# A change to a kernel

A Trainium2 kernel in raw Bass. Each change is traced through the code before it is run; then its result is given, and at the end why.

## The inputs

From the reference program:

~~~python
D_MODEL = 1024
BATCH = 1
SEQ = 256
DEPTH = 2
GRID_W = 64
CTX_LEN = 256
HEAD_DIM = 64
ATT_WIDTH = D_MODEL // 2
ML_WIDTH = D_MODEL // 4
POOL_WIDTH = D_MODEL - ATT_WIDTH - ML_WIDTH
MIX_WIDTH = ATT_WIDTH + ML_WIDTH + POOL_WIDTH
ATT_HEADS = ATT_WIDTH // HEAD_DIM
ATT_KV_HEADS = ATT_HEADS // 4
KV_WIDTH = ATT_KV_HEADS * HEAD_DIM
ML_HEADS = ML_WIDTH // HEAD_DIM
POOL_WINDOWS = (2, 4, 8, 16)
POOL_GROUPS = len(POOL_WINDOWS)
POOL_GROUP_DIM = POOL_WIDTH // POOL_GROUPS
N_GATES = 4 * ML_HEADS
IN_SPLITS = (ATT_WIDTH, KV_WIDTH, KV_WIDTH, ML_WIDTH, ML_WIDTH, ML_WIDTH, ML_WIDTH, N_GATES, POOL_WIDTH)
IN_WIDTH = sum(IN_SPLITS)
IN_OFFSETS = tuple(int(o) for o in np.cumsum(IN_SPLITS)[:-1])
D_FF = -(-8 * D_MODEL // (3 * 256)) * 256
Q_BLOCK = 128
CHUNK = 128
ROPE_THETA = 10000.0
EPS = 1e-6
F32 = jnp.float32
DEPTH_2 = 1
NORM_EPS = 1e-6
D_FF_2 = 2816
ATTN_HEAD_DIM = 64
ATTN_HEADS_PER_GROUP = 4
ATTN_GROUPS = ((128, 1), (512, 4), (2048, 16))
def setup_inputs(seed=0):
    out = dict(first_inputs(seed))
    for name, value in second_inputs(seed + 1).items():
        if name != "x":
            out[name + "_2"] = value
    return out
def setup_inputs(seed=0):
    import zlib
    import numpy as np
    out = dict(_drawn_inputs(seed))
    spreads = {}
    factors = {'q_norm': 8.0,
     'k_norm': 8.0,
     'ml_norm': 7.679,
     'gate_bias_2': 4.885,
     'rwkv_w2_2': 8.0,
     'rwkv_a0_2': 4.299,
     'rwkv_a2_2': 4.651,
     'rwkv_k_k_2': 5.367,
     'rwkv_k_a_2': 3.812,
     'rwkv_ln_w_2': 4.188,
     'rwkv_ln_b_2': 8.0,
     'ffn2_norm_2': 3.095}
    for name, (base, spread) in spreads.items():
        noise = np.random.default_rng([zlib.crc32(name.encode()), seed]).standard_normal(out[name].shape)
        drawn = base * np.exp(spread * noise) if base else spread * noise
        out[name] = jnp.asarray(drawn.astype(out[name].dtype))
    for name, factor in factors.items():
        out[name] = (out[name] * factor).astype(out[name].dtype)
    return out
~~~

## The kernel

This version passes the check below. Parts that the changes do not touch are left out, as marked.

~~~python
from contextlib import ExitStack
import numpy as np
import concourse.bass as bass
from concourse import mybir
F32 = mybir.dt.float32
F32R = mybir.dt.float32r
ALU = mybir.AluOpType
ACT = mybir.ActivationFunctionType
AX = mybir.AxisListType.X
P = 128
D = 1024
KT = D // P
T = 256
TA = 2 * T
HD = 64
DEPTH = 2
FF = 2816
FT = FF // P
ADA_UNITS, ADA_COLS = 24, 256
ADA_FIRST = 2 * D // ADA_COLS
# ... lines 21 to 30 left out
RING = 3
W_SLOTS = 3
AQ, MQ, MO, MK, AK, FM_TILES = 0, 4, 6, 8, 10, 11
MV, MG, AV, PP, TM = 0, 260, 276, 404, 660
TMA, TMB = 272, TM - AV
# ... lines 36 to 83 left out
        lo, hi = np.maximum(t - w // 2, 0), np.minimum(t + w // 2, T)
# ... lines 85 to 116 left out
CONSTS = constant_table()
COMMON = ("ident", "ones", "blockones", "fold")
# ... lines 119 to 125 left out
CONST_N = COMMON_N + max(ONE_N + COND_N, TWO_N)
# ... lines 127 to 131 left out
PAR_AT, PAR_N = column_map([(f"{n}{l}", k) for l in range(DEPTH) for n, k in PAR1] + PAR2)
# ... lines 133 to 141 left out
for _l in range(DEPTH):
# ... lines 143 to 164 left out
    for tt, (lo, hi) in ((0, a), (1, a), (0, b), (1, b), (2, a), (3, a), (2, b), (3, b)):
# ... lines 166 to 179 left out
UNITS, FIRST_OF_KIND = [], {}
# ... lines 181 to 184 left out
        FIRST_OF_KIND[name] = _count[kind]
    UNITS.append((name, i, COLUMNS[name][i], kind, _count[kind]))
    _count[kind] += 1
def load_all(name):
    for i in range(len(COLUMNS[name])):
        load_next(name, i)
ADA_STEPS = 13
# ... lines 192 to 201 stand in the diff
        for _x, (_p, _i) in enumerate(FILL_UNITS):
            if fill_split_step(_l, _x) == _n:
                load_next(f"{_p}{_l}", _i)
        if _l == 0 and 0 <= _n < ADA_STEPS:
            load_next("ada0", ADA_FIRST + _n)
# ... lines 207 to 209 left out
        for _i in range(_f):
# ... lines 211 to 217 left out
        for _i in range(len(COLUMNS[f"down{_l}_{_x}"])):
# ... lines 219 to 223 left out
for _n, _, _ in PHASES[[n for n, _, _ in PHASES].index("up2_0"):]:
    load_all(_n)
SPLIT_UNITS = [u for u, x in enumerate(UNITS) if x[3] == "split"]
RAW_UNITS = [u for u, x in enumerate(UNITS) if x[3] == "raw"]
GROUPS, FIRST_GROUP = [], {}
def groups(name, n, banks, act, dve, at=None):
    FIRST_GROUP[name] = len(GROUPS)
    for x in range(n):
        bank = (GROUPS[-1][0] + GROUPS[-1][1]) % 4 if GROUPS else 0
# ... lines 233 to 240 left out
for _l in range(DEPTH):
    groups(f"tma{_l}", 1, 4, 1, 1)
    for _i, (_tile, _full) in enumerate(FM_ORDER[:FILL_FROM]):
# ... lines 244 to 249 left out
for _i in range(6):
# ... lines 251 to 268 left out
for _u in SPLIT_UNITS:
    _n, _i = UNITS[_u][:2]
# ... lines 271 to 282 left out
    elif _n[:2] == "fm":
        _l = int(_n[2])
        _end = max(fill_group(_l, x) for x, p in enumerate(FILL[_l]) if p[:2] == ("fm", _i))
    elif _n[:3] == "tmb":
        _l = int(_n[3])
# ... lines 288 to 297 left out
for _s, _u in enumerate(SPLIT_UNITS):
    _n, _i = UNITS[_u][:2]
# ... lines 300 to 308 left out
NORMS = [(0, TA), (0, TA), (0, TA), (T, T)] + [(T, T)] * 5
LATE = {4: 5, 7: 7}
# ... lines 311 to 317 stand in the diff
    def __init__(self, eng, sem):
        self.eng, self.sem, self.n = eng, sem, 0
# ... lines 320 to 323 left out
def build(nc, dram, out):
    ctx = ExitStack()
    with ctx:
        def sb(name, *shape):
            return ctx.enter_context(nc.sbuf_tensor(name, [P, *shape], F32))
        def sem(name):
            return ctx.enter_context(nc.semaphore(name))
        xT = sb("xT", KT, TA)
# ... lines 332 to 337 left out
        const = sb("const", CONST_N)
        par = sb("par", PAR_N)
        mod = [sb(f"mod{x}", 48, 2) for x in range(DEPTH)]
        scl = [sb(f"scl{x}", 2, KT, 2) for x in range(DEPTH)]
        eps_col = sb("eps_col", 8)
        late_gain, late_root = sb("late_gain", KT), sb("late_root", KT)
        root_col = sb("root_col", 8)
# ... lines 345 to 348 left out
        H_IN = TM_AT + 4 * TM
# ... lines 350 to 365 left out
        h_in = over("h_in", H_IN, [KT, 2, TA])
# ... lines 367 to 380 left out
        ps = ctx.enter_context(nc.psum_tensor("ps", [P, 8, 512], F32))
        def K(name):
            at, n = CONST_AT[name]
            return const[:, at:at + n]
        def C(name, j=0, n=1, rows=slice(0, P)):
            at, _ = PAR_AT[name]
            return par[rows, at + j:at + j + n]
# ... lines 388 to 395 left out
        square = a(3 * TA).rearrange("p (b t) -> p b t", b=3)
        rstd = a(TA)
        stage_buf = a(2 * TA).rearrange("p (b n) -> p b n", b=2)
        proj = work[:, PROJ:TM_AT].rearrange("p (m t) -> p m t", t=TA)
        tm = work[:, TM_AT:H_IN].rearrange("p (k c) -> p k c", c=TM)
        par_in, const_in, first_in, x_in, second_in, lora2_in = (sem(f"{x}_in") for x in ("par", "const", "first", "x", "second", "lora2"))
        loaded = [sem(f"loaded{j}") for j in range(RING)]
        raw_done, unit_done = sem("raw_done"), sem("unit_done")
        w_high, w_low = sem("w_high"), sem("w_low")
        group_done, act_emptied, dve_emptied = sem("group_done"), sem("act_emptied"), sem("dve_emptied")
        chains = {e: sem(f"{e}_chain") for e in ("act", "dve", "pool")}
        stored = sem("stored")
        links = {}
        def link(ins):
            links["dve"](ins)
        def alink(ins):
            links["act"](ins)
        def load_unit(sp, u):
            name, i, cols, _, _ = UNITS[u]
            if GATES_AT <= u < GATES_AT + RING:
                sp.wait_ge(gates_done, (2 * KT - 2, 2 * KT - 2, 2 * KT)[u - GATES_AT])
            elif u >= RING:
                _, _, _, kind, x = UNITS[u - RING]
                if kind == "raw":
                    sp.wait_ge(raw_done, x + 1)
                else:
                    sp.wait_ge(w_low, x + 1)
            sp.dma_start(ring[:, u % RING, 0:cols], dram[f"w_{name}"][i, :, 0:cols]).then_inc(loaded[u % RING], 16)
# ... lines 424 to 428 left out
        def load_gate(sp, j):
            if j < 4:
                sp.wait_ge(w_low, UNITS[GATES_AT - (3, 3, 1, 1)[j]][4] + 1)
            else:
                sp.wait_ge(gates_done, j - 3)
            sp.dma_start(gate_raw[j % 4], dram["w_gates"][j]).then_inc(gate_in[j % 4], 16)
# ... lines 435 to 457 left out
        def act_split(act, upto):
            while split_upto["act"] < min(upto, len(SPLIT_UNITS)):
                s = split_upto["act"]
                u = SPLIT_UNITS[s]
                cols = UNITS[u][2]
                act.wait_ge(loaded[u % RING], 16 * (u // RING + 1))
                if HAD[s] is not None:
                    kind, count = RELEASE[HAD[s]]
                    act.wait_ge(group_done if kind == "group" else unit_done, count)
                act.activation(slots[SLOT[s]][:, 0, 0:cols], ring[:, u % RING, 0:cols], ACT.Copy).then_inc(w_high, 1)
                split_upto["act"] += 1
        def dve_split(dve, upto):
            while split_upto["dve"] < min(upto, len(SPLIT_UNITS)):
                s = split_upto["dve"]
                u = SPLIT_UNITS[s]
                cols = UNITS[u][2]
                dve.wait_ge(w_high, s + 1)
                dve.tensor_tensor(slots[SLOT[s]][:, 1, 0:cols], ring[:, u % RING, 0:cols], slots[SLOT[s]][:, 0, 0:cols],
                                  ALU.subtract).then_inc(w_low, 1)
                split_upto["dve"] += 1
        def pe_weights(pe, s):
            pe.wait_ge(w_low, s + 1)
        def pe_group(pe, g):
            if (b := BEFORE[g]) is not None:
                if ACT_EMPTIED[b]:
                    pe.wait_ge(act_emptied, ACT_EMPTIED[b])
                if DVE_EMPTIED[b]:
                    pe.wait_ge(dve_emptied, DVE_EMPTIED[b])
            return GROUPS[g][0]
# ... lines 487 to 490 left out
        def token_tile(pe, o, s, at, cols, high, low, first, final):
            pe.matmul(o, high, slots[SLOT[s]][:, 0, at:at + cols], start=first, stop=False)
            pe.matmul(o, high, slots[SLOT[s]][:, 1, at:at + cols], start=False, stop=False)
            return pe.matmul(o, low, slots[SLOT[s]][:, 0, at:at + cols], start=False, stop=final)
        def pe_residual(pe, phase, h, c0, n, kt, norm=None, order=None, first=0, late=None):
            s0, g0 = FIRST_OF_KIND[phase], FIRST_GROUP[phase]
# ... lines 497 to 520 left out
        def dve_residual(dve, phase, c0, n, gates, norm=None):
            s0, g0 = FIRST_OF_KIND[phase], FIRST_GROUP[phase]
# ... lines 523 to 543 left out
        def act_residual(act, phase, c0, n, norm=None):
            s0, g0 = FIRST_OF_KIND[phase], FIRST_GROUP[phase]
            kt = FFN_PARTS[int(phase[4])][int(phase[6])] if phase[:4] == "down" else KT
            for m in range(KT):
                if m < KT - 1 or norm is None:
                    act_split(act, s0 + ((m + 1) * kt - 1) // TPU + 1 + AHEAD)
                if norm is not None:
# ... lines 551 to 556 left out
                    if norm in UNSCALED:
                        act.activation(h_lat[:, m, 0, :], xT[:, m, T:TA], ACT.Copy, scale=gain_of(norm, m)).then_inc(h_high, 1)
            if norm is not None:
                act_split(act, s0 + (KT * kt - 1) // TPU + 1 + AHEAD + (norm == 6))
        norm_sq, norm_add, norm_sum, norm_rt, norm_x = (sem(f"norm_{x}") for x in ("sq", "add", "sum", "rt", "x"))
        h_high, h_low = sem("h_high"), sem("h_low")
        x_ready = sem("x_ready")
        def act_square(act, r, m):
            c0, n = NORMS[r]
            if r and m == 0:
                act.wait_ge(norm_sum, SUMS_DONE[r - 1])
            elif m >= 3 and r == 0:
                act.wait_ge(first_add, m - 2)
            elif m >= 3:
                act.wait_ge(norm_add, ADDS * (SUMS[r] - 1) + m - 2)
            at = square_at(r, m)
            ins = act.activation(square[:, at, 0:n], xT[:, m, c0:c0 + n], ACT.Square, scale=1.0 / 32)
            if r == 4:
                ins = act.activation(square[:, at, T:TA], xT[:, m, T:TA], ACT.Square, scale=late_root[:, m:m + 1])
            ins.then_inc(norm_sq, 1)
# ... lines 577 to 580 left out
        def pool_sums(pool, r):
            n = norm_width(r)
            for m in range(1, KT - 1):
# ... lines 584 to 586 left out
                pool.tensor_tensor(square[:, 0, 0:n], square[:, 0, 0:n], square[:, square_at(r, m), 0:n], ALU.add).then_inc(norm_add, 1)
        first_add = sem("first_add")
        def dve_first_sums(dve):
            for m in range(1, KT):
                dve.wait_ge(norm_sq, m + 1)
# ... lines 592 to 611 stand in the diff
                                   start=(at == 0 and tt == 0), stop=(at > 0), skip_group_check=True)
            mm.then_inc(norm_sum, 1)
            if r == 1:
                pe_ada_fold(pe, ADA_GAP)
        def pe_spread(pe, r):
            tiles = NORMS[r][1] // P
            pe.wait_ge(norm_rc, COLUMN_NORMS.index(r) + 1)
            for tt in range(tiles):
                mm = pe.matmul(ps[:, 4 + tt // 2, tt * P:(tt + 1) * P], root_col[:, tt:tt + 1].broadcast_to([P, P]), K("ident"),
                               start=True, stop=True)
                if tt % 2:
                    mm.then_inc(norm_bc, 1)
# ... lines 624 to 634 stand in the diff
            pe.matmul(ps[:, 5, 0:n], K("ones"), square[:, 0, 0:n], start=True, stop=False)
            pe.wait_ge(norm_sq, KT * SUMS[r] + KT)
            pe.matmul(ps[:, 5, 0:n], K("ones"), square[:, square_at(r, KT - 1), 0:n], start=False, stop=True).then_inc(norm_sum, 1)
        def act_root_ready(act):
            act.activation(eps_col[:, 2:3], eps_col[:, 0:1], ACT.Sqrt)
        def act_root(act, r):
            _, n = NORMS[r]
            act.wait_ge(norm_sum, SUMS_DONE[r])
            root, width = (root_col, n // P) if r in COLUMN_NORMS else (rstd, n)
            act.activation(root[:, 0:width], ps[:, 5, 0:width], ACT.Sqrt, bias=eps_col[:, 0:1]).then_inc(norm_rt, 1)
        root_row = sem("root_row")
        def act_root_row(act):
            act.wait_ge(norm_bc, SPREAD[6] + 1)
            act.activation(rstd[:, 0:T], ps[:, 4, 0:T], ACT.Copy).then_inc(root_row, 1)
        def norm_pieces(r):
            return [(s * T, s * T + T) for s in range(NORMS[r][1] // T)]
# ... lines 651 to 654 left out
        def dve_norm(dve, r, dst, scale, low=None, before=None):
            c0, n = NORMS[r]
            dve.wait_ge(norm_rt, SUMS[r] + 1)
            if r in COLUMN_NORMS:
                roots = [ps[:, 4 + lo // T, lo:hi] for lo, hi in norm_pieces(r)]
                dve.reciprocal(root_col[:, 0:n // P], root_col[:, 0:n // P]).then_inc(norm_rc, 1)
            else:
                roots = [rstd[:, lo:hi] for lo, hi in norm_pieces(r)]
                link(dve.reciprocal(rstd[:, 0:n], rstd[:, 0:n]))
            if before is not None:
                before()
            if r == 6:
                roots = [rstd[:, 0:T]]
                dve.wait_ge(root_row, 1)
            per = n // T
            def low_part(m):
                h, shift = low
                for x, (lo, hi) in enumerate(norm_pieces(r)):
                    dve.wait_ge(h_high, H_DONE[r] + m * per + x + 1)
                    src, high, o = dst(m, lo, hi), h[:, m, 0, lo:hi], h[:, m, 1, lo:hi]
                    if shift is None:
                        ins = dve.tensor_tensor(o, src, high, ALU.subtract)
# ... lines 677 to 683 stand in the diff
                        if m == 0 and r in COLUMN_NORMS:
                            dve.wait_ge(norm_bc, SPREAD[r] + x + 1)
                        dve.scalar_tensor_tensor(out=dst(m, lo, hi), in0=xT[:, m, c0 + lo:c0 + hi], scalar=scale(m, x),
                                                 in1=roots[x], op0=ALU.mult, op1=ALU.mult).then_inc(norm_x, 1)
                if first is not None and m == 0:
                    dve_split(dve, first + 1)
                    low_part(0)
                elif m >= 1 and low is not None and (first is None or m > 1):
                    low_part(m - 1)
                if first is not None and m == 2:
                    dve_split(dve, first + 2)
        def act_high(act, r, src, h, shift):
            for m in range(KT):
                for x, (lo, hi) in enumerate(norm_pieces(r)):
                    act.wait_ge(norm_x, NORM_X[r] + m * (NORMS[r][1] // T) + x + 1)
                    if shift is None:
                        ins = act.activation(h[:, m, 0, lo:hi], src(m, lo, hi), ACT.Copy)
# ... lines 701 to 708 stand in the diff
            return late_gain[:, m:m + 1] if norm == 4 else C("mix_norm" if norm == 6 else "ffn2_norm", m)
        def dve_late_gains(dve):
            dve.tensor_tensor(late_gain[:, :], C("final_norm", 0, KT), C("ffn1_norm", 0, KT), ALU.mult)
            link(dve.tensor_scalar(late_root[:, :], C("final_norm", 0, KT), 1.0 / 32, None, ALU.mult))
        def dve_late_low(dve, norm, m):
            dve.wait_ge(h_high, H_DONE[UNSCALED[norm]] + m + 1)
            dve.scalar_tensor_tensor(out=h_lat[:, m, 1, :], in0=xT[:, m, T:TA], scalar=gain_of(norm, m), in1=h_lat[:, m, 0, :],
                                     op0=ALU.mult, op1=ALU.subtract).then_inc(h_low, 1)
        late_v, late_rt, up_scaled = sem("late_v"), sem("late_rt"), sem("up_scaled")
        def act_late_root(act, norm):
            if norm == 4:
                act.wait_ge(norm_sum, SUMS_DONE[4])
                act.activation(rstd[:, T:TA], ps[:, 5, 0:T], ACT.Sqrt, bias=eps_col[:, 0:1])
                act.activation(square[:, 0, 0:T], ps[:, 5, 0:T], ACT.Identity, scale=EPS, bias=eps_col[:, 3:4]).then_inc(norm_rt, 1)
# ... lines 723 to 726 left out
        def dve_late_root(dve, norm):
            dve.wait_ge(norm_rt, SUMS[norm] + 1)
            if norm == 4:
                dve.tensor_tensor(rstd[:, 0:T], ps[:, 5, T:TA], square[:, 0, 0:T], ALU.add).then_inc(late_v, 1)
# ... lines 731 to 736 left out
        def pe_h_tile(pe, r, k):
            pe.wait_ge(h_low, H_DONE[r] + (k + 1) * (NORMS[r][1] // T))
        def scaled_in(m, lo, hi):
            return proj[:, m, lo:hi]
# ... lines 741 to 755 left out
        def pe_ffn(pe, r, norm, next_norm):
            hidden, h, n, c0 = ffn_operands(r)
            for x, f in enumerate(FFN_PARTS[r]):
                up = f"up{r}_{x}"
                for i in range(f):
# ... lines 761 to 775 left out
                    if r == 1 and i == 0:
                        pe_weights(pe, s + 1)
                        second = pe_group(pe, g + 1)
# ... lines 779 to 833 left out
        def dve_ffn(dve, r, gates, next_norm):
            hidden, _, n, c0 = ffn_operands(r)
            for x, f in enumerate(FFN_PARTS[r]):
                up = f"up{r}_{x}"
                for i in range(f):
# ... lines 839 to 854 left out
                    dve.tensor_tensor(hidden[:, i, 1, :], t, hidden[:, i, 0, :], ALU.subtract).then_inc(h_gated, 1)
# ... lines 856 to 858 left out
        cond_ready, ada_rows, ada_cols = (sem(f"ada_{x}") for x in ("cond", "rows", "cols"))
        ADA_FOLD = 256
        ADA_GAP = ADA_FIRST + ADA_STEPS
        ADA_GAP_BANKS = (7, 6, 7)
        FIRST_SUM = 5
        def ada_products(pe, x, bank):
            w = raw_unit(pe, x)
            for k in range(KT):
                g = k % 4
                mm = pe.matmul(ps[32 * g:32 * g + 32, bank, 0:ADA_COLS], cond[:, k, :], w[:, k * ADA_COLS:(k + 1) * ADA_COLS],
                               start=(k < 4), stop=(k >= 4), tile_position=(0, 32 * g), skip_group_check=True)
            mm.then_inc(raw_done, 1)
        def ada_row(x):
            return (stage_buf if x < ADA_UNITS else square)[:, x % 2, 0:ADA_COLS]
        def ada_fold(pe, x, i):
            for m in range(2):
                at = ADA_FOLD + 4 * i + 2 * m
                mm = pe.matmul(ps[:, 7, at:at + 2], ada_row(x)[:, m * P:(m + 1) * P], K("fold")[:, 0:2], start=True, stop=True)
            return mm
        def take_ada(act, x, bank):
            act.wait_ge(raw_done, x + 1)
            act.activation(ada_row(x), ps[:, bank, 0:ADA_COLS], ACT.Copy).then_inc(ada_rows, 1)
# ... lines 881 to 916 stand in the diff
            if x in (ADA_GAP - 1, ADA_UNITS - 1, ADA_UNITS + ADA_FIRST - 1):
                mm.then_inc(ada_cols, 1)
# ... lines 919 to 933 left out
        def pool_ada(pool):
# ... lines 935 to 937 left out
            pool.wait_ge(h_low, H_DONE[1] + PIECES[1])
            for n in range(2 * units):
# ... lines 940 to 950 left out
                pool.tensor_tensor(p_sum[:, x % 2, :], w[:, 0:ADA_COLS], w[:, ADA_COLS:2 * ADA_COLS], ALU.add).then_inc(p_acc, 1)
# ... lines 952 to 964 left out
        def dve_mod(dve, layer, first):
            lo, hi = (0, ADA_TILES) if first else (ADA_TILES, 48 if layer else 2 * ADA_GAP)
            at = ADA_FOLD
            link(dve.tensor_tensor(mod[layer][:, lo:hi, :], ps[:, 7, at + 2 * lo:at + 2 * hi].rearrange("p (m s) -> p m s", s=2),
                                   C(f"b_ada{layer}", lo, hi - lo).unsqueeze(2).broadcast_to([P, hi - lo, 2]), ALU.add))
            part, i, name = (1, 0, "norm_mix") if first else (4, 1, "norm_ffn")
            link(dve.scalar_tensor_tensor(out=scl[layer][:, i], in0=mod[layer][:, part * KT:(part + 1) * KT, :], scalar=1.0,
                                          in1=C(f"{name}{layer}", 0, 8).unsqueeze(2).broadcast_to([P, KT, 2]),
                                          op0=ALU.add, op1=ALU.mult))
# ... lines 974 to 980 stand in the diff
        def unit_tokens(layer, full):
            return (0, TA) if full or layer < DEPTH - 1 else (T, T)
        def fm_out(layer, i, m):
# ... lines 984 to 1004 stand in the diff
                pe_group(pe, FIRST_GROUP[f"fm{layer}_{i}"])
                pe_weights(pe, s)
                for m in range(2):
                    for k in range(KT):
                        mm = weight_tile(pe, fm_out(layer, i, m), s, (m * KT + k) * P, P, h_in[:, k, 0, c0:c0 + n],
# ... lines 1010 to 1012 left out
                mm.then_inc(group_done, 1)
# ... lines 1014 to 1037 left out
        def evacuate_project(eng, copy, mine, split, layer, me, gate_rows):
            s0, g = FIRST_OF_KIND[f"fm{layer}"], FIRST_GROUP[f"tma{layer}"]
# ... lines 1040 to 1065 left out
        def pe_fill(pe, layer, x):
# ... lines 1067 to 1072 left out
            for k in range(k0, k1):
# ... lines 1074 to 1077 left out
                else:
                    tok = slice(m * P, (m + 1) * P)
# ... lines 1080 to 1145 left out
                act.wait_ge(qk_ss, QK_SUMS[layer])
            return act.activation(qk_sq[:, 0:n], src, ACT.Square, scale=0.125)
# ... lines 1148 to 1154 stand in the diff
            act.activation(qk_scale[:, 4], sums[:, 4], ACT.Sqrt, bias=eps_col[:, 0:1]).then_inc(qk_rt, 1)
        def dve_rot_gain(dve, layer):
            for x, name in enumerate(("q_norm", "k_norm")):
                ins = dve.tensor_scalar(rot_gain[x], K("rot1"), C(f"{name}{layer}"), None, ALU.mult)
            link(ins)
        def dve_qk_tile(dve, layer, step):
# ... lines 1161 to 1168 left out
            dve.tensor_tensor(a, a, t, ALU.add).then_inc(qk_r, 1)
        def dve_qk_scales(dve, layer):
# ... lines 1171 to 1174 left out
            dve.tensor_copy(key_rows, qk_scale[:, 4].rearrange("p t b -> p (t b)").unsqueeze(2).broadcast_to([P, 8, HD])).then_inc(qk_kb, 1)
# ... lines 1176 to 1195 left out
        def pe_attention(pe, layer):
# ... lines 1197 to 1200 left out
            for i in range(n + 2):
# ... lines 1202 to 1210 left out
                if i == 1:
                    pe_readout(pe, layer)
# ... lines 1213 to 1220 stand in the diff
                    if p >= 2:
                        pe.wait_ge(at_out, base // 2 + p - 1)
                    for s in range(nk // P):
                        for b in range(2):
                            mm = pe.matmul(ps[64 * b:64 * b + 64, p % 2, 0:P], tm[:, s, AV + 64 * b:AV + 64 * b + 64],
                                           probsT[(2 * p + b) % 4][:, s * P:(s + 1) * P], start=(s == 0), stop=(s == nk // P - 1),
                                           skip_group_check=True)
                            if s == nk // P - 1:
                                mm.then_inc(at_o, 1)
                if 1 <= i <= n:
                    for x in (2 * i - 2, 2 * i - 1):
                        pe.wait_ge(at_p, base + x + 1)
                        if x >= 2:
                            pe.wait_ge(at_pt, base + x - 1)
# ... lines 1235 to 1241 stand in the diff
            n = len(units)
            for i in range(n + 5):
# ... lines 1244 to 1247 left out
                if i < n:
# ... lines 1249 to 1252 left out
                    act.activation(probs[i % 4][:, 0:nk], ps[:, score_bank(i), 0:nk], ACT.Exp, scale=qk_scale[:, j, qt, b:b + 1],
                                   bias=at_small[:, 1, i:i + 1], accum_out=at_small[:, 2, i:i + 1]).then_inc(at_exp, 1)
# ... lines 1255 to 1297 left out
        def pe_pool_means(pe, layer):
            last = FIRST_GROUP[f"out{layer}"] - 1
            pe.wait_ge(act_emptied, ACT_EMPTIED[last])
            for seg in pool_segments(layer):
                for g in range(4):
                    b = 64 * (g % 2)
                    for s in range(2):
                        mm = pe.matmul(ps[b:b + 64, seg, (g // 2) * T:(g // 2 + 1) * T],
                                       tm[:, 2 * seg + s, PP + 64 * g:PP + 64 * g + 64],
                                       K("band")[:, (s * 4 + g) * T:(s * 4 + g + 1) * T], start=(s == 0), stop=(s == 1),
                                       skip_group_check=True)
# ... lines 1309 to 1390 left out
        def pe_mlstm(pe, layer):
# ... lines 1392 to 1402 left out
            def sums(h):
# ... lines 1404 to 1412 left out
                                           vones[:, s, h, :], start=(s == src[0]), stop=(s == src[-1]))
                mm.then_inc(ml_num, 1)
# ... lines 1415 to 1425 stand in the diff
                hh = 4 * layer + h
                b = 64 * (h % 2)
# ... lines 1428 to 1562 left out
        def dve_mlstm(dve, layer):
# ... lines 1564 to 1577 left out
            def outputs(h):
                hh = 4 * layer + h
                dve.wait_ge(ml_num, hh + 1)
                both = ps[:, 2:4, 0:260].rearrange("p d (t c) -> p d t c", c=65)[:, :, t0:4]
# ... lines 1582 to 1623 left out
            dve.tensor_tensor(hsum[:, t0:4], hnum[:, 0, t0:4], hnum[:, 1, t0:4], ALU.add).then_inc(ml_hsum, 1)
# ... lines 1625 to 1630 left out
            dve.wait_ge(ml_rt, layer + 1)
            link(dve.reciprocal(hss[:, 1, 0:nn], hss[:, 1, 0:nn]))
# ... lines 1633 to 1639 stand in the diff
        def dve_readout(dve, layer):
            c0, _ = unit_tokens(layer, False)
# ... lines 1642 to 1692 left out
        def pe_qkv(pe):
            s0, g0 = FIRST_OF_KIND["qk"], FIRST_GROUP["qk"]
# ... lines 1695 to 1715 left out
            for c in range(2):
                bank = pe_group(pe, FIRST_GROUP["v"] + c)
                for k in range(KT):
# ... lines 1719 to 1721 left out
                    for tt in range(2):
                        tok = slice(tt * P, (tt + 1) * P)
# ... lines 1724 to 1856 left out
        def act_dilated(act, step):
            if step < len(S_UNITS):
# ... lines 1859 to 1862 left out
                act.activation(s_probs[step % 2][:, 0:w], s_masked[:, 0:w], ACT.Exp, scale=0.125,
                               bias=s_small[:, 1, step:step + 1], accum_out=s_small[:, 2, step:step + 1]).then_inc(at_exp, 1)
# ... lines 1865 to 1910 left out
        def act_second(act):
            first = FIRST_OF_KIND["rkv"]
# ... lines 1913 to 2550 left out
        def pe_rwkv_out(pe):
            s0, g0 = FIRST_OF_KIND["rwkv_out"], FIRST_GROUP["rwkv_out"]
# ... lines 2553 to 2575 left out
        def dve_attn_up(dve, i):
            g = FIRST_GROUP["attn_up"] + i
            dve.wait_ge(gate_taken, 2 * RW_GROUPS)
            dve.wait_ge(group_done, g + 1)
            dve.tensor_tensor(ya[:, 2 * i:2 * i + 2, :], two(ps[:, GROUPS[g][0], :]), gate_out[0][:, 2 * i:2 * i + 2, :], ALU.mult)\
                .then_inc(dve_emptied, 1)
        def dve_merge(dve):
            dve_attn_up(dve, 2)
            dve_attn_up(dve, 3)
            for i in range(4):
                g = FIRST_GROUP["rwkv_out"] + i
                dve.wait_ge(group_done, g + 1)
# ... lines 2588 to 2590 left out
                dve.tensor_tensor(y, y, ya[:, 2 * i:2 * i + 2, :], ALU.add).then_inc(mg_sum, 1)
# ... lines 2592 to 2601 left out
        def scale_of(layer, i, both):
            return lambda m, x: scl[layer][:, i, m, (x if both else 1):(x if both else 1) + 1]
        def shift_of(layer, part, both):
            return lambda m, x: mod[layer][:, part * KT + m, (x if both else 1):(x if both else 1) + 1]
        def plain(name):
            return lambda m, x: C(name, m)
        OUT_ORDER = [4, 5, 6, 7, 0, 1, 2, 3]
# ... lines 2609 to 2615 stand in the diff
                pe_mlstm(pe, layer)
                pe_attention(pe, layer)
# ... lines 2618 to 2621 left out
            pe_second(pe)
            pe_rwkv(pe)
# ... lines 2624 to 2645 stand in the diff
                act_residual(act, f"out{layer}", c0, n, norm=2 * layer + 1)
                act_root(act, 2 * layer + 1)
                if layer == 0:
                    act_high(act, 1, scaled_both, h_both, shift_of(0, 3, True))
# ... lines 2650 to 2652 left out
            act.dma_start(const[:, COMMON_N:COMMON_N + TWO_N], dram["const2"]).then_inc(second_in, 16)
# ... lines 2654 to 2665 left out
        def _(dve):
            links["dve"] = Chain(dve, chains["dve"])
            dve.memset(eps_col[:, 0:1], EPS)
# ... lines 2669 to 2685 stand in the diff
                dve_residual(dve, f"out{layer}", c0, n, gate_of(layer, 2))
                if layer == 0:
                    dve_norm(dve, 1, scaled_both, scale_of(0, 1, True), (h_both, shift_of(0, 3, True)))
# ... lines 2689 to 2704 left out
        def _(pool):
            links["pool"] = Chain(pool, chains["pool"])
            pool.wait_ge(first_in, 16)
# ... lines 2708 to 2714 left out
            pool.wait_ge(second_in, 16)
# ... lines 2716 to 2718 left out
            pool_sums(pool, 8)
        @block.sync
# ... lines 2721 to 2731 stand in the diff
                        load_gate(sp, j)
                load_unit(sp, u)
            for m in range(0, KT, 4):
                sp.wait_ge(norm_x, NORM_X[8] + m + 4)
                sp.dma_start(out[:, m:m + 4, :], h2[:, m:m + 4, :]).then_inc(stored, 16)
            sp.wait_ge(stored, 32)
# ... lines 2738 to 2751 left out
def layout(i):
# ... lines 2753 to 2785 left out
    par = np.zeros((P, PAR_N), np.float32)
# ... lines 2787 to 2810 left out
    const = np.concatenate([CONSTS[k] for k in COMMON + BLOCK1], 1)
    const2 = np.concatenate([CONSTS[k] for k in BLOCK2], 1)
    lora2 = np.concatenate([wa2, g2[:P], g2b], 1)
    return {"par": par, "const": const, "const2": const2, "lora2": lora2, "x": x, **{f"w_{k}": v for k, v in w.items()}}
def kernel(**inputs):
# ... lines 2816 to 2818 left out
    arrays, dram = {}, {}
    for name, a in layout(inputs).items():
        arrays[f"{name}_dram"] = a = np.ascontiguousarray(a, dtype=np.float32)
        dram[name] = nc.dram_tensor(f"{name}_dram", a.shape, F32, kind="ExternalInput").ap()
# ... lines 2823 to 2827 left out
~~~

## The check

Each version is built for the chip and then run in the instruction-level simulator with its race detector on. The run must end, and the outputs must be finite and agree with the reference within bounds. A version can fail by a data race, a semaphore race, a deadlock, NaN or inf, wrong values, a read of memory that it has not written, or a refusal by the build. The simulator fills memory that was never written with NaN and refuses most reads of bytes that still belong to an earlier tile.

## Change 1, to the kernel above

~~~diff
--- before.py
+++ after.py
@@ -192,10 +192,13 @@
 ADA_TILES_1 = 20
 def ada_at_tile(t):
     return range(min(ADA_FIRST, t * ADA_FIRST // ADA_TILES_1), min(ADA_FIRST, (t + 1) * ADA_FIRST // ADA_TILES_1))
-for _i in range(ADA_FIRST):
+ADA_ORDER = [_part * KT // 2 + _j for _j in range(KT // 2) for _part in range(2)]
+load_all("tma0")
+for _i in ADA_ORDER:
     load_next("ada0", _i)
 for _l in range(DEPTH):
-    load_all(f"tma{_l}")
+    if _l:
+        load_all(f"tma{_l}")
     for _i in range(FILL_FROM):
         load_next(f"fm{_l}", _i)
     for _n in range(-1, STEPS):
@@ -311,7 +314,7 @@
 UNSCALED = {**LATE, 6: "six"}
 SUMS = [0, 1, 2, 3, 4, None, 5, 6, 7]
 ADDS = KT - 2
-COLUMN_NORMS = [1, 2, 3, 6, 8]
+COLUMN_NORMS = [0, 1, 2, 3, 6, 8]
 SPREAD = [sum(NORMS[x][1] // T for x in COLUMN_NORMS if x < r) for r in range(len(NORMS))]
 SUMS_DONE = [sum(x is not None for x in SUMS[:r + 1]) for r in range(len(SUMS))]
 class Chain:
@@ -592,20 +595,12 @@
                 if m >= 2:
                     dve.wait_ge(first_add, m - 1)
                 dve.tensor_tensor(square[:, 0, :], square[:, 0, :], square[:, square_at(0, m), :], ALU.add).then_inc(first_add, 1)
-        def pe_first_sum(pe):
-            pe.wait_ge(first_add, KT - 1)
-            pe.matmul(ps[:, 5, :], K("ones"), square[:, 0, :], start=True, stop=True).then_inc(norm_sum, 1)
         norm_rc, norm_bc = sem("norm_rc"), sem("norm_bc")
-        def pe_idle(pe, n, bank):
-            for _ in range(n):
-                pe.matmul(ps[:, bank, 0:P], K("ident"), K("ident"), start=True, stop=True)
         def pe_column_sums(pe, r):
             tiles = NORMS[r][1] // P
             pe.wait_ge(norm_add, ADDS * SUMS[r])
             for at in (0, square_at(r, KT - 1)):
                 if at:
-                    if r in (2, 3):
-                        pe_idle(pe, 6, 6)
                     pe.wait_ge(norm_sq, KT * SUMS[r] + KT)
                 for tt in range(tiles):
                     mm = pe.matmul(ps[:, 5, tt:tt + 1], square[:, at, tt * P:(tt + 1) * P], K("ones")[:, 0:1],
@@ -624,11 +619,7 @@
         def pe_square_sums(pe, r):
             if r in COLUMN_NORMS:
                 pe_column_sums(pe, r)
-                if r in (2, 3):
-                    pe_idle(pe, 4, 6)
                 pe_spread(pe, r)
-                if r in (2, 3):
-                    pe_idle(pe, 14, 6)
                 return
             n = norm_width(r)
             pe.wait_ge(norm_add, ADDS * SUMS[r])
@@ -677,7 +668,7 @@
                     else:
                         ins = dve.scalar_tensor_tensor(out=o, in0=src, scalar=shift(m, x), in1=high, op0=ALU.add, op1=ALU.subtract)
                     ins.then_inc(h_low, 1)
-            first = FIRST_OF_KIND[f"tma{r // 2}"] if r in (0, 2) else None
+            first = FIRST_OF_KIND["tma1"] if r == 2 else None
             for m in range(KT + 1):
                 if m < KT:
                     for x, (lo, hi) in enumerate(norm_pieces(r)):
@@ -701,8 +692,6 @@
                     else:
                         ins = act.activation(h[:, m, 0, lo:hi], src(m, lo, hi), ACT.Identity, bias=shift(m, x))
                     ins.then_inc(h_high, 1)
-                if r == 0 and m == 0:
-                    act_split(act, FIRST_OF_KIND["tma0"] + 2)
                 if r == 1 and 1 <= m + 1 < len(ADA_GAP_BANKS):
                     take_ada(act, ADA_GAP + m + 1, ADA_GAP_BANKS[m + 1])
         def gain_of(norm, m):
@@ -881,36 +870,91 @@
         def pe_warm(pe, n):
             for _ in range(n):
                 pe.matmul(ps[:, 0, 0:COND_N], const[:, cond_at:cond_at + P], const[:, cond_at:cond_at + COND_N], start=True, stop=True)
-        def pe_ada(pe):
+        ada_pair = sem("ada_pair")
+        first_shift, first_scale = (mod[0][:, part * KT:(part + 1) * KT, :] for part in range(2))
+        def pe_first_unit(pe, x):
+            ada_products(pe, x, 6)
+        def pe_first_fold(pe, x):
+            pe.wait_ge(ada_rows, x + 1)
+            mm = ada_fold(pe, x, ADA_ORDER[x])
+            if x % 2:
+                mm.then_inc(ada_pair, 1)
+        def pe_first_norm(pe):
+            pe.wait_ge(first_add, KT - 1)
+            for tt in range(TA // P):
+                mm = pe.matmul(ps[:, 5, tt:tt + 1], square[:, 0, tt * P:(tt + 1) * P], K("ones")[:, 0:1],
+                               start=(tt == 0), stop=True, skip_group_check=True)
+            mm.then_inc(norm_sum, 1)
+            pe_spread(pe, 0)
+        def pe_first(pe):
             pe.wait_ge(cond_ready, 2)
             pe_warm(pe, 3)
-            for x in range(ADA_FIRST + 1):
-                if x < ADA_FIRST:
-                    if x >= 2:
-                        pe.wait_ge(ada_rows, x - 1)
-                    ada_products(pe, x, 4 + 2 * (x % 2))
-                if x == 0:
-                    pe.wait_ge(const_in, 16)
-                else:
-                    pe.wait_ge(ada_rows, x)
-                    mm = ada_fold(pe, x - 1, x - 1)
-                    if x == ADA_FIRST:
-                        mm.then_inc(ada_cols, 1)
-                if x < ADA_FIRST - 1:
-                    pe_warm(pe, 9 if x == RING - 1 else 1)
-                if x == FIRST_SUM:
-                    pe_first_sum(pe)
-        def act_ada(act):
-            for x in range(ADA_FIRST):
-                if x == RING:
-                    act.wait_ge(x_in, 16)
-                for m in {RING: range(4), RING + 1: range(4, KT)}.get(x, ()):
-                    act_square(act, 0, m)
-                if x == RING + 1:
-                    act_root_ready(act)
-                if x == FIRST_SUM + 1:
-                    act_root(act, 0)
-                take_ada(act, x, 4 + 2 * (x % 2))
+            pe.wait_ge(const_in, 16)
+            pe_warm(pe, 14)
+            pe_first_unit(pe, 0)
+            pe_first_fold(pe, 0)
+            pe_first_unit(pe, 1)
+            pe_first_fold(pe, 1)
+            pe_first_norm(pe)
+            bank = pe_group(pe, FIRST_GROUP["tma0"])
+            for j in range(1, KT // 2):
+                pe_first_unit(pe, 2 * j)
+                pe_tma_rows(pe, 0, bank, 2 * j - 2)
+                pe_first_fold(pe, 2 * j)
+                pe_first_unit(pe, 2 * j + 1)
+                pe_tma_rows(pe, 0, bank, 2 * j - 1)
+                pe_first_fold(pe, 2 * j + 1)
+            pe_tma_rows(pe, 0, bank, KT - 2)
+            pe_tma_rows(pe, 0, bank, KT - 1)
+        def act_first(act):
+            act_root_ready(act)
+            act_split(act, 2)
+            for m in range(KT):
+                act.wait_ge(x_in, 16 if m < KT // 2 else 32)
+                act_square(act, 0, m)
+            take_ada(act, 0, 6)
+            act_root(act, 0)
+            take_ada(act, 1, 6)
+            for j in range(KT // 2):
+                act_first_high(act, 2 * j)
+                if j < KT // 2 - 1:
+                    take_ada(act, 2 * j + 2, 6)
+                act_first_high(act, 2 * j + 1)
+                if j < KT // 2 - 1:
+                    take_ada(act, 2 * j + 3, 6)
+                if j == KT // 2 - 2:
+                    act_split(act, FIRST_OF_KIND["fm0"] + 1)
+        def act_first_high(act, m):
+            for x, (lo, hi) in enumerate(norm_pieces(0)):
+                act.wait_ge(norm_x, 2 * m + x + 1)
+                act.activation(h_in[:, m, 0, lo:hi], scaled_in(m, lo, hi), ACT.Identity, bias=first_shift[:, m, x:x + 1])\
+                    .then_inc(h_high, 1)
+        def dve_first(dve):
+            dve_split(dve, 2)
+            dve_first_sums(dve)
+            dve.wait_ge(norm_rt, 1)
+            dve.reciprocal(root_col[:, 0:TA // P], root_col[:, 0:TA // P]).then_inc(norm_rc, 1)
+            for j in range(KT // 2):
+                pair = slice(2 * j, 2 * j + 2)
+                dve.wait_ge(ada_pair, j + 1)
+                both = lambda v: v.rearrange("p (a m) s -> p a m s", a=2)[:, :, pair, :]
+                sums = ps[:, 7, ADA_FOLD:ADA_FOLD + 4 * KT].rearrange("p (m s) -> p m s", s=2)
+                link(dve.tensor_tensor(both(mod[0][:, 0:2 * KT, :]), both(sums),
+                                       both(C("b_ada0", 0, 2 * KT).unsqueeze(2).broadcast_to([P, 2 * KT, 2])), ALU.add))
+                link(dve.scalar_tensor_tensor(out=scl[0][:, 0, pair, :], in0=first_scale[:, pair, :], scalar=1.0,
+                                              in1=C("norm_mix0", 2 * j, 2).unsqueeze(2).broadcast_to([P, 2, 2]),
+                                              op0=ALU.add, op1=ALU.mult))
+                for m in (2 * j, 2 * j + 1):
+                    for x, (lo, hi) in enumerate(norm_pieces(0)):
+                        if m == 0:
+                            dve.wait_ge(norm_bc, x + 1)
+                        dve.scalar_tensor_tensor(out=scaled_in(m, lo, hi), in0=xT[:, m, lo:hi], scalar=scl[0][:, 0, m, x:x + 1],
+                                                 in1=ps[:, 4 + x, lo:hi], op0=ALU.mult, op1=ALU.mult).then_inc(norm_x, 1)
+                for m in (2 * j, 2 * j + 1):
+                    for x, (lo, hi) in enumerate(norm_pieces(0)):
+                        dve.wait_ge(h_high, 2 * m + x + 1)
+                        dve.scalar_tensor_tensor(out=h_in[:, m, 1, lo:hi], in0=scaled_in(m, lo, hi), scalar=first_shift[:, m, x:x + 1],
+                                                 in1=h_in[:, m, 0, lo:hi], op0=ALU.add, op1=ALU.subtract).then_inc(h_low, 1)
         def pe_ada_fold(pe, x):
             pe.wait_ge(ada_rows, x + 1)
             mm = ada_fold(pe, x, x % ADA_UNITS)
@@ -974,7 +1018,7 @@
         last_gates = sem("last_gates")
         def dve_last_gates(dve):
             lo, n = 2 * ADA_GAP, 48 - 2 * ADA_GAP
-            dve.wait_ge(ada_cols, 3)
+            dve.wait_ge(ada_cols, 2)
             dve.tensor_tensor(mod[0][:, lo:, :], ps[:, 7, ADA_FOLD + 2 * lo:ADA_FOLD + 96].rearrange("p (m s) -> p m s", s=2),
                                    C("b_ada0", lo, n).unsqueeze(2).broadcast_to([P, n, 2]), ALU.add).then_inc(last_gates, 1)
             dve.wait_ge(last_gates, 1)
@@ -984,21 +1028,24 @@
             _, n = unit_tokens(layer, FM_ORDER[i][1])
             bank = GROUPS[FIRST_GROUP[f"fm{layer}_{i}"]][0]
             return ps[:, bank + m, 0:n] if n == TA else ps[:, bank, m * n:(m + 1) * n]
+        def pe_tma_rows(pe, layer, bank, k):
+            s = FIRST_OF_KIND[f"tma{layer}"] + 2 * k // KT
+            if k % (KT // 2) == 0:
+                pe_weights(pe, s)
+            pe_h_tile(pe, 2 * layer, k)
+            for tt in range(4):
+                tok = slice(tt * P, (tt + 1) * P)
+                mm = token_tile(pe, ps[:, bank + tt, 0:TMA], s, k % (KT // 2) * TMA, TMA, h_in[:, k, 0, tok],
+                                h_in[:, k, 1, tok], k == 0, k == KT - 1)
+            if k == KT // 2 - 1:
+                mm.then_inc(unit_done, 1)
+            if k == KT - 1:
+                mm.then_inc(group_done, 1)
         def pe_project(pe, layer):
-            s0, g = FIRST_OF_KIND[f"tma{layer}"], FIRST_GROUP[f"tma{layer}"]
-            bank = pe_group(pe, g)
-            for k in range(KT):
-                s = s0 + 2 * k // KT
-                if k % (KT // 2) == 0:
-                    pe_weights(pe, s)
-                pe_h_tile(pe, 2 * layer, k)
-                for tt in range(4):
-                    tok = slice(tt * P, (tt + 1) * P)
-                    mm = token_tile(pe, ps[:, bank + tt, 0:TMA], s, k % (KT // 2) * TMA, TMA, h_in[:, k, 0, tok],
-                                    h_in[:, k, 1, tok], k == 0, k == KT - 1)
-                if k == KT // 2 - 1:
-                    mm.then_inc(unit_done, 1)
-            mm.then_inc(group_done, 1)
+            if layer:
+                bank = pe_group(pe, FIRST_GROUP[f"tma{layer}"])
+                for k in range(KT):
+                    pe_tma_rows(pe, layer, bank, k)
             for i, (tile, full) in enumerate(FM_ORDER[:FILL_FROM]):
                 c0, n = unit_tokens(layer, full)
                 s = FIRST_OF_KIND[f"fm{layer}"] + i
@@ -1148,7 +1195,7 @@
         def act_qk_roots(act, layer):
             act.wait_ge(qk_ss, QK_SUMS[layer + 1])
             if layer == 0:
-                act.wait_ge(ada_cols, 2)
+                act.wait_ge(ada_cols, 1)
             sums = ps[:, 7, QK_AT:QK_AT + 40].rearrange("p (m t b) -> p m t b", t=4, b=2)
             t0 = ml_tiles(layer)[0]
             act.activation(qk_scale[:, 0:4, t0:4], sums[:, 0:4, t0:4], ACT.Sqrt, bias=eps_col[:, 0:1])
@@ -1213,8 +1260,6 @@
                 if i >= 2:
                     p = i - 2
                     nk = units[2 * p][3]
-                    if i >= n:
-                        pe_idle(pe, 6 if i == n else 4, 2)
                     pe.wait_ge(at_pt, base + 2 * p + 2)
                     if p == 0:
                         pe.wait_ge(ml_mixed, layer + 1)
@@ -1235,7 +1280,6 @@
                         for s in range(units[x][3] // P):
                             mm = pe.transpose(ps[:, 6 + x % 2, s * P:(s + 1) * P], probs[x % 4][:, s * P:(s + 1) * P], K("ident"))
                         mm.then_inc(at_t, 1)
-            pe_idle(pe, 6, 2)
             pe.wait_ge(at_out, base // 2 + n)
         def act_attention(act, layer):
             units, base = attention_units(layer), AT_BASE[layer]
@@ -1415,11 +1459,7 @@
             if layer == 0:
                 pe_fill(pe, 0, 0)
             pe.wait_ge(first_in, 16)
-            if layer:
-                pe_idle(pe, 10, 7)
             running_max(0, 0)
-            if layer:
-                pe_idle(pe, 18, 7)
             pe_fill(pe, layer, EARLY[layer] - 1)
             running_max(0, 1)
             for h in range(4):
@@ -1633,7 +1673,7 @@
             hs = hsum[:, t0:4].rearrange("p t h v -> p (t h) v")
             dve.tensor_tensor(hs, hs, hss[:, 1, 0:nn].unsqueeze(2).broadcast_to([P, nn, 64]), ALU.mult)
             if layer == 0:
-                dve.wait_ge(ada_cols, 2)
+                dve.wait_ge(ada_cols, 1)
                 dve_mod(dve, 0, False)
             dve.drain().then_inc(ml_hn, 1)
             dve_pool_mix(dve, layer)
@@ -2609,7 +2649,7 @@
         block = ctx.enter_context(nc.Block())
         @block.tensor
         def _(pe):
-            pe_ada(pe)
+            pe_first(pe)
             for layer in range(DEPTH):
                 c0, n = unit_tokens(layer, False)
                 pe_project(pe, layer)
@@ -2624,22 +2664,19 @@
             pe_merge(pe)
             pe_merged_first(pe)
             pe_residual(pe, "w_o", merged, 0, T, KT, norm=7, first=2)
-            pe_idle(pe, 12, 6)
             pe_ffn(pe, 3, 7, 8)
         @block.scalar
         def _(act):
             links["act"] = Chain(act, chains["act"])
             act.wait_ge(par_in, 16)
             act.activation(cond[:, :, 0:2], C("cond", 0, 16).rearrange("p (k s) -> p k s", s=2), ACT.Silu).then_inc(cond_ready, 1)
-            act_ada(act)
+            act_first(act)
             for layer in range(DEPTH):
                 c0, n = unit_tokens(layer, False)
                 if layer:
                     act_root(act, 2 * layer)
                     act_split(act, FIRST_OF_KIND[f"tma{layer}"] + 2)
-                else:
-                    act_split(act, FIRST_OF_KIND["tma0"] + 1)
-                act_high(act, 2 * layer, scaled_in, h_in, shift_of(layer, 0, True))
+                    act_high(act, 2, scaled_in, h_in, shift_of(1, 0, True))
                 evacuate_project(act, act_copy(act), act_emptied, act_split, layer, 0, act_gate_rows)
                 act_mlstm(act, layer)
                 act_attention(act, layer)
@@ -2669,17 +2706,15 @@
             dve.memset(eps_col[:, 1:2], GN_EPS)
             dve.memset(eps_col[:, 3:4], EPS * EPS)
             dve.memset(cond[:, :, 2:32], 0.0).then_inc(cond_ready, 1)
-            dve_first_sums(dve)
+            dve_first(dve)
+            def second_conditioning():
+                dve.wait_ge(ada_cols, 3)
+                dve_mod(dve, 1, False)
+                dve_mod(dve, 1, True)
             for layer in range(DEPTH):
                 c0, n = unit_tokens(layer, False)
-                def before(layer=layer):
-                    if layer == 0:
-                        dve.wait_ge(ada_cols, 1)
-                    else:
-                        dve.wait_ge(ada_cols, 4)
-                        dve_mod(dve, 1, False)
-                    dve_mod(dve, layer, True)
-                dve_norm(dve, 2 * layer, scaled_in, scale_of(layer, 0, True), (h_in, shift_of(layer, 0, True)), before)
+                if layer:
+                    dve_norm(dve, 2, scaled_in, scale_of(1, 0, True), (h_in, shift_of(1, 0, True)), second_conditioning)
                 evacuate_project(dve, dve_copy(dve), dve_emptied, dve_split, layer, 1, dve_gate_rows)
                 dve_mlstm(dve, layer)
                 dve_attention(dve, layer)
@@ -2721,11 +2756,13 @@
         def _(sp):
             sp.dma_start(par[:, :], dram["par"]).then_inc(par_in, 16)
             load_unit(sp, 0)
+            load_unit(sp, 1)
+            for x in range(2):
+                sp.dma_start(xT[:, x * KT // 2:(x + 1) * KT // 2, :].rearrange("p k t -> p (k t)"),
+                             dram["x"][:, x * KT // 2 * TA:(x + 1) * KT // 2 * TA]).then_inc(x_in, 16)
             sp.dma_start(const[:, 0:COMMON_N], dram["const"][:, 0:COMMON_N]).then_inc(const_in, 16)
-            for u in range(1, len(UNITS)):
-                if u == RING:
-                    sp.dma_start(xT[:, :, :].rearrange("p k t -> p (k t)"), dram["x"]).then_inc(x_in, 16)
-                if u == RAW_UNITS[ADA_FIRST - 1] + 4:
+            for u in range(2, len(UNITS)):
+                if u == RAW_UNITS[ADA_FIRST - 1] + 2:
                     sp.dma_start(const[:, COMMON_N:COMMON_N + ONE_N], dram["const"][:, COMMON_N:COMMON_N + ONE_N]).then_inc(first_in, 16)
                 if u == GATES_AT:
                     for j in range(2 * KT):
~~~

### Trace

1. The diff, in order.
- Load order: `load_all("tma0")` goes first, then ada0 in `ADA_ORDER`.
- `COLUMN_NORMS` gains 0, so `SPREAD` and the `norm_rc` index shift.
- `pe_first_sum`, `pe_idle` and every idle call are removed.
- `dve_norm` and `act_high` lose their r == 0 splits.
- `pe_ada` and `act_ada` become `pe_first`, `act_first` and `dve_first`, on banks 4-7, `ada_rows`, the new `ada_pair`, `norm_sum`, `norm_rc`, `norm_bc`, `norm_x`, `h_high` and `h_low`.
- `ada_cols` waits drop by one.
- `pe_tma_rows` is cut out of `pe_project`, on banks from `FIRST_GROUP["tma0"]`.
- The engine bodies call the new functions.
- On sync, units 0 and 1 load first, x comes as two DMAs on `x_in`, and the first_in point moves to `RAW_UNITS[...] + 2`.

2. Unit order. `ADA_FIRST` = 2·1024/256 = 8 and `ADA_ORDER` = 0,4,1,5,2,6,3,7. Units 0 and 1 are tma0 and units 2 to 9 are raw x = 0 to 7. Does the fold land in the right columns? `at = ADA_FOLD + 4 * i + 2 * m` with i = `ADA_ORDER[x]` puts unit j at shift tiles 2j and 2j+1, and unit 4+j at the matching scale tiles. `both(...)[:, :, pair, :]` reads exactly those. This closes.

3. Ring. Unit 3 reuses slot 0 and waits `w_low` 1, unit 4 waits `w_low` 2, and unit 5 waits `raw_done` 1. The two splits come from `act_split(act, 2)` and `dve_split(dve, 2)` at the start of their queues. Unit 10 (fm0) waits for unit 7, x = 5, so `raw_done` 6. Its `act_split` sits after `take_ada` of 7, which needs `raw_done` 8, so the ring does not block it. The first_in trigger was 7+4 = 11 and is now 9+2 = 11, the same unit.

4. Norm counters. `pe_spread(pe, 0)` waits `norm_rc` 1, which the DVE reciprocal gives. tt = 1 and tt = 3 raise `norm_bc` to 2, and DVE waits x+1, that is 1 and 2. `SPREAD` of later norms grows by 2 to match. `norm_sum` still gets one increment for r = 0. `ada_cols` keeps its three increments in `pe_ada_fold` after losing the one from `pe_ada`, so the lowered waits agree.

5. Start of ScalarE. `act_root_ready` reads `eps_col[:, 0:1]`. The writer is `dve.memset(eps_col[:, 0:1], EPS)` on VectorE. Before the read, ACT waits only `par_in`, which the sync DMA raises. It does not wait `cond_ready`. Formerly the call came after `take_ada`, whose `raw_done` followed PE's `cond_ready` 2 and hence the memsets. No printed line now orders this pair, so it is a possible data race. The memset has no input to wait for while ACT waits for a DMA, so in time the value is likely there.

6. x loads. Both halves raise `x_in` by 16 with no wait between, and ACT squares m < 4 after `x_in` 16. The Trainium skill's DMA page says two in-flight DMAs sharing one semaphore let a wait pass before the first has fully landed, because the later one's engines can fill the count. So the wait for 16 can be met by mixed increments. This is a possible semaphore race; the wait for 32 is sound.

7. First trips on TensorE, in queue order:
- `pe_first_unit(pe, 0)` raises `raw_done` to 1.
- `pe_first_fold(pe, 0)` waits `ada_rows` 1.
- `pe_first_unit(pe, 1)` raises `raw_done` to 2.
- `pe_first_fold(pe, 1)` waits `ada_rows` 2.
- `pe_first_norm(pe)` then raises `norm_sum` to 1.

8. First trips on ScalarE, in queue order, after the squares:
- `take_ada(act, 0, 6)` waits `raw_done` 1 and raises `ada_rows` to 1.
- `act_root(act, 0)` runs `act.wait_ge(norm_sum, SUMS_DONE[r])`.
- `take_ada(act, 1, 6)` would raise `ada_rows` to 2.

`SUMS[0]` is 0, not None, so `SUMS_DONE[0]` = 1.

9. Can these two queues pass each other? PE stands at fold 1 needing `ada_rows` 2. The only raise to 2 is `take_ada(act, 1, 6)`, behind `act_root` on ACT. ACT stands at `act_root` needing `norm_sum` 1. The first raise of `norm_sum` for r = 0 is in `pe_first_norm`, behind fold 1 on PE. Other `norm_sum` increments are in later norms, which PE issues after `pe_first`. `ada_rows` is raised only in `take_ada`, and every remaining call is behind `act_root` on ACT. The waits stand in each engine's own instruction stream, so neither can be skipped. This is a two-engine cycle, independent of timing.

10. The remainder of the first phase. In the pair loop, fold 2 follows `pe_tma_rows(k=0)`, which waits `h_low` 2. DVE raises that after reading bank 7 for pair 0, so the bank 7 write does not meet that read. Bank 6 is rewritten only after the fold's `ada_rows` wait. The tma0 group starts at bank 0 (`if GROUPS else 0`) and spans banks 0-3, apart from bank 6 in use by ACT. Warm matmuls in bank 0 precede it on the same engine. DVE's scaled product has one PSUM tensor input, `ps[:, 4 + x, lo:hi]`, which is legal. `link` stands after the writes to `mod` and `scl` that later reads need. Nothing here breaks the cycle.

11. DVE meanwhile finishes `dve_first_sums` (its `norm_sq` counts come before `take_ada` 0 on ACT) and parks on `norm_rt` 1, which `act_root` would give. Sync soon stops too, since raw units past the first two are never consumed.

12. Weighing. The cycle between `pe_first_fold(pe, 1)` and `act_root(act, 0)` holds on every schedule and stops the run near its beginning. The unordered `eps_col` read and the shared `x_in` count are earlier in program order but depend on timing or on the detector reporting them; the first of them is the main rival. The forecast is a deadlock, with a data race next and a semaphore race third.

Verdict before the run: it deadlocks (chance of passing: 2 in 100).

### Result

The version failed with a data race.

~~~text
RaceCondition: Single-core race (core 0)
READ(eps_col) without proper synchronization with prior op WRITE(eps_col) which is DVE instruction #1, but this READ is only synchronized with DVE instructions through #0.
Prior Instruction I-16326 : DVE Memset out=[dt.float32@eps_col_set:[[8, 128], [1, 1]]] mode=Const constant=897988541 
Current Instruction I-13963 : ACT Activation out=[dt.float32@eps_col_set+2:[[8, 128], [1, 1]]] in=[dt.float32@eps_col_set:[[8, 128], [1, 1]], 0, 1, 0] func=ActivationFunctionType.Sqrt 
~~~

## Trying a fix

Step 5 found it: the READ is `act_root_ready` on `eps_col`, and DVE instruction #1 is its memset. Waiting for `cond_ready` 2 supplies the order, since the `cond` memset follows. The holding findings of steps 6 and 9, `x_in` and the PE/ACT cycle, need mending too.

~~~diff
--- before.py
+++ after.py
@@ -872,4 +872,5 @@
                 pe.matmul(ps[:, 0, 0:COND_N], const[:, cond_at:cond_at + P], const[:, cond_at:cond_at + COND_N], start=True, stop=True)
         ada_pair = sem("ada_pair")
+        x_halves = (x_in, sem("x_rest_in"))
         first_shift, first_scale = (mod[0][:, part * KT:(part + 1) * KT, :] for part in range(2))
         def pe_first_unit(pe, x):
@@ -895,6 +896,6 @@
             pe_first_fold(pe, 0)
             pe_first_unit(pe, 1)
+            pe_first_norm(pe)
             pe_first_fold(pe, 1)
-            pe_first_norm(pe)
             bank = pe_group(pe, FIRST_GROUP["tma0"])
             for j in range(1, KT // 2):
@@ -908,8 +909,9 @@
             pe_tma_rows(pe, 0, bank, KT - 1)
         def act_first(act):
+            act.wait_ge(cond_ready, 2)
             act_root_ready(act)
             act_split(act, 2)
             for m in range(KT):
-                act.wait_ge(x_in, 16 if m < KT // 2 else 32)
+                act.wait_ge(x_halves[2 * m // KT], 16)
                 act_square(act, 0, m)
             take_ada(act, 0, 6)
@@ -2760,5 +2762,5 @@
             for x in range(2):
                 sp.dma_start(xT[:, x * KT // 2:(x + 1) * KT // 2, :].rearrange("p k t -> p (k t)"),
-                             dram["x"][:, x * KT // 2 * TA:(x + 1) * KT // 2 * TA]).then_inc(x_in, 16)
+                             dram["x"][:, x * KT // 2 * TA:(x + 1) * KT // 2 * TA]).then_inc(x_halves[x], 16)
             sp.dma_start(const[:, 0:COMMON_N], dram["const"][:, 0:COMMON_N]).then_inc(const_in, 16)
             for u in range(2, len(UNITS)):
~~~

The wait orders the memset before the square root. With `pe_first_norm` ahead of fold 1, `norm_sum` 1 no longer needs `ada_rows` 2, so `act_root` and then `take_ada` 1 can run. Each half of x has its own full count. One semaphore is added. The main risk is a later race, or a wait in a left-out line that relies on the old order, since the simulator stopped near the start. Chance of passing: 77 in 100.

The patched version passed the check.

The run confirms the three mends together; none was run alone, and the patched version was not run on a chip. The patch cures the fault: ACT waits for both `cond_ready` increments. The new wait also holds ACT for its own Silu, which the Sqrt does not need. The second x load may still be in flight during the squares of the first half, which wait only for the first load; this takes one more semaphore. The cycle could also be opened on ACT, by putting `take_ada(act, 1, 6)` before `act_root(act, 0)`.

## Why change 1 failed

The rule that decides is in the message: ACT was ordered only through DVE instruction #0. In the old kernel the Sqrt came at `x == RING + 1`, after `take_ada` had waited `raw_done`, which PE raises only after `pe.wait_ge(cond_ready, 2)`.

On a chip the race is real: the Trainium skill calls engines unsynchronized without a semaphore. Its effect is unclear (not run), since no printed line reads `eps_col` column 2.

The trace in hindsight. Step 5 found the pair and the missing wait, but softened it with "in time the value is likely there". Step 12 then put it below the deadlock because it would "depend on timing or on the detector". A race detector judges ordering, not arrival time, and the printed order shows no ACT wait on DVE before the Sqrt. The Sqrt also precedes the split, the squares and `act_root`, where ACT would stall, so this report comes first.

The cycle in step 9 still follows from the code, but the failing run did not reach it. The patched version removes it by placing `pe_first_norm(pe)` before `pe_first_fold(pe, 1)`. The shared count of step 6 is a race by the rule for such waits: the second load's increments come neither after the wait for 16 nor after the increments that it counts. `x_halves` gives each half its own semaphore. Whether the checker would have reported that count is not run.

To carry over. When a call moves to the start of an engine's stream, list the waits that used to stand before it and find which one ordered its inputs. Rank an unordered read by where it is issued, ahead of a stall that comes later on the same engine.
